# A change to a kernel

A Trainium2 kernel in raw Bass. Each change is traced through the code before it is run; then its result is given, and at the end why.

## The inputs

From the reference program:

~~~python
D_MODEL = 1024
BATCH = 1
SEQ = 1024
DEPTH = 1
PLE_DIM = 256
BRANCH_WIDTH = D_MODEL // 2
HEAD_DIM = 128
RET_HEADS = BRANCH_WIDTH // HEAD_DIM
GDN_HEADS = BRANCH_WIDTH // HEAD_DIM
LRU_WIDTH = BRANCH_WIDTH
LRU_BLOCKS = 8
LRU_C = 8.0
CONV_WIDTH = 4
CHUNK = 64
N_BRANCHES = 3
ROPE_BASE = 10000.0
N_EXPERTS = 64
TOP_K = 8
N_GROUPS = 8
TOPK_GROUPS = 4
EXPERT_FF = 256
SHARED_FF = 256
ROUTED_SCALE = 2.5
MOE_BLOCK = 256
LN_EPS = 1e-5
DN_ALPHA = (2 * DEPTH) ** 0.25
DN_BETA = (8 * DEPTH) ** -0.25
IN_SPLITS = (BRANCH_WIDTH, BRANCH_WIDTH, BRANCH_WIDTH, BRANCH_WIDTH,
             3 * BRANCH_WIDTH, BRANCH_WIDTH, GDN_HEADS, GDN_HEADS,
             LRU_WIDTH, LRU_WIDTH,
             N_BRANCHES * D_MODEL)
D_IN = sum(IN_SPLITS)
kernel_name = 'hybrid_ret_gdn_rglru_moe_deepnorm'
~~~

The reference program's inputs, by name, type and shape:

~~~text
x: float32 [1, 1024, 1024]
p: float32 [1, 1, 1024, 256]
ln_in_g: float32 [1024]
ln_in_b: float32 [1024]
w_in: float32 [1, 1024, 8200]
b_in: float32 [1, 8200]
ret_norm_g: float32 [1, 512]
ret_norm_b: float32 [1, 512]
gdn_conv_w: float32 [1, 4, 1536]
gdn_a_log: float32 [1, 4]
gdn_dt_bias: float32 [1, 4]
gdn_norm_g: float32 [1, 128]
lru_conv_w: float32 [1, 4, 512]
lru_conv_b: float32 [1, 512]
lru_w_r: float32 [1, 8, 64, 64]
lru_b_r: float32 [1, 512]
lru_w_i: float32 [1, 8, 64, 64]
lru_b_i: float32 [1, 512]
lru_lambda: float32 [1, 512]
w_branch: float32 [1, 3, 512, 1024]
w_out: float32 [1, 1024, 1024]
ln1_g: float32 [1, 1024]
ln1_b: float32 [1, 1024]
router_w: float32 [1, 1024, 64]
router_b: float32 [1, 64]
exp_w_gu: float32 [1, 64, 1024, 512]
exp_w_down: float32 [1, 64, 256, 1024]
sh_w_gu: float32 [1, 1024, 512]
sh_w_down: float32 [1, 256, 1024]
ple_w_e: float32 [1, 256, 1024]
ple_w_g: float32 [1, 1024, 1024]
ple_b_g: float32 [1, 1024]
ln2_g: float32 [1, 1024]
ln2_b: float32 [1, 1024]
~~~

## The kernel

This version passes the check below. Parts that the changes do not touch are left out, as marked.

~~~python
import math
from contextlib import ExitStack
import numpy as np
import concourse.bass as bass
from concourse import mybir
F32 = mybir.dt.float32
I32 = mybir.dt.int32
ALU = mybir.AluOpType
ACT = mybir.ActivationFunctionType
AX = mybir.AxisListType
P = 128
SEQ = 1024
D = 1024
NT = SEQ // P
KD = D // P
W = 512
H = 4
CH = W // P
HALF = 512
# ... lines 20 to 26 left out
QD = D // 4
# ... lines 28 to 47 left out
    at = 0
# ... lines 49 to 57 left out
    for last, rows in ((2, 216), (4, 192), (8, 176), (12, 168), (16, 160), (20, 152), (25, 144), (34, 136)):
# ... lines 59 to 65 left out
    at = {r: (i + 0.5) / len(double) for i, r in enumerate(double)}
# ... lines 67 to 72 left out
    at = 0
# ... lines 74 to 81 left out
def constant_table():
    out = np.zeros((P, N_CONSTS), np.float32)
    def put(name, a):
        at, n = CONSTS[name]
        out[:, at:at + n] = np.asarray(a, np.float32).reshape(P, n)
    i = np.arange(P)
    row, col = i[:, None], i[None, :]
# ... lines 89 to 93 left out
        half = slice(lo, lo + HP)
# ... lines 95 to 127 left out
ARENA = 53000
def build(nc, a, out):
    ctx = ExitStack()
    with ctx:
# ... lines 132 to 135 left out
        A = ctx.enter_context(nc.sbuf_tensor("arena", [P, ARENA], F32))
        PS = ctx.enter_context(nc.psum_tensor("banks", [P, 8, 512], F32))
# ... lines 138 to 145 left out
        top = [0]
        def carve(n, at=None):
            at0 = top[0] if at is None else at
            if at is None:
                top[0] += n
            assert at0 + n <= ARENA, (at0, n)
            return A[:, at0:at0 + n]
# ... lines 153 to 157 left out
        def col(name, i, n=1):
            at, _ = COLS[name]
            return cols[:, at + i:at + i + n]
        ident = const("ident")
# ... lines 162 to 164 left out
        hT = carve(KD * SEQ).rearrange("p (k s) -> p k s", k=KD)
        base = top[0]
        def region():
            top[0] = base
        r_w = [nc.alloc_semaphore(name=f"r_w{i}") for i in range(2)]
# ... lines 170 to 172 left out
        h_saved = nc.alloc_semaphore(name="h_saved")
        ret_saved = nc.alloc_semaphore(name="ret_saved")
        pads_in = nc.alloc_semaphore(name="pads_in")
        R_RING = base + 3 * NT * W + CH * SEQ
        PADS = SEQ + 4
        G_RING = base + 3 * CH * PADS + 2 * NT * W
        G_Y = G_RING + 2 * KD * W
        L_RAW = ARENA - CH * PADS - CH * SEQ
        L_YL = ARENA - CH * SEQ
        O_W = ARENA - KD * D
        r_ring = [carve(KD * W, R_RING + i * KD * W).rearrange("p (k n) -> p k n", k=KD) for i in range(2)]
        bias3 = carve(3 * W, R_RING + 2 * KD * W)
        QUNITS = 6
# ... lines 186 to 192 stand in the diff
        wo = [carve(KD * HALF, O_W + j * KD * HALF).rearrange("p (k n) -> p k n", k=KD) for j in range(2)]
        R_GROUPS = (C_RQ, C_RK, C_RV, C_RG, C_LX, C_LG)
        def lay(start, end):
            at = [start]
            def take(n):
                at[0] += n
                assert at[0] <= end, (at[0], end)
# ... lines 200 to 221 left out
        q3, k3, v3 = (tok3(carve(NT * W)) for _ in range(3))
# ... lines 223 to 230 left out
        top[0] += 2 * KD * W + 3 * W
        qr, kr, kd_r, ta, tb = (carve(W) for _ in range(5))
        qTs, kTs, qTd, sT, on_r, yt = (carve(W) for _ in range(6))
        cen = carve(W, R_RING + 2 * KD * W + W)
        sq_r = carve(W, R_RING + 2 * KD * W)
# ... lines 236 to 242 stand in the diff
        db = [qr[:, i * W // 2:(i + 1) * W // 2] for i in range(2)]
        u_tok = [kr[:, i * W // 2:(i + 1) * W // 2] for i in range(2)]
        u_rg = [carve(W, R_RING + 2 * KD * W + i * 2 * W) for i in range(2)]
        assert top[0] <= L_RAW
# ... lines 247 to 252 left out
        r_p, r_cb, r_s, r_t = (sem("r_" + n) for n in ("product", "combined", "weight_sums", "token_sums"))
        (r_job, r_evD, r_evA, r_chain, r_rot, r_tq, r_tk, r_qT, r_kT, r_qTd, r_sc, r_sT, r_dS, r_S,
         r_o, r_var, r_rstd, r_on, r_to, r_yt, r_y) = (sem("r_" + n) for n in (
# ... lines 256 to 266 left out
        def project_channels(pe, wt, bank, ct, half):
            for k in range(KD):
                last = nc.tensor.matmul(PS[:, bank, :], wt[:, k, ct * P:(ct + 1) * P],
                                        hT[:, k, half * HALF:(half + 1) * HALF],
                                        start=(k == 0), stop=(k == KD - 1))
            return last
        def tok_quarter(j, half):
            return hT[:, 4 * j:4 * j + 4, half * HALF:(half + 1) * HALF]
        def in_quarter(wt, c, j, lo, n):
# ... lines 276 to 283 stand in the diff
            return Q_CB + 8 * ((n - Q_AT) // 7) + (1, 2, 3, 4, 6, 7, 8)[(n - Q_AT) % 7]
        def combined(n):
            if n < RG_AT:
                return 9 * (n // 7) + (1, 2, 3, 4, 7, 8, 9)[n % 7]
            return RG_CB + 8 * ((n - RG_AT) // 7) + (1, 2, 3, 4, 6, 7, 8)[n % 7]
        def ret_sync(sp):
# ... lines 290 to 292 left out
            sp.dma_start(r_ring[0], w_cols(R_GROUPS[0], W)).then_inc(r_w[0], 16)
# ... lines 294 to 296 left out
            sp.dma_start(r_ring[1], w_cols(R_GROUPS[1], W)).then_inc(r_w[1], 16)
# ... lines 298 to 308 left out
            for t in range(NT):
                sp.wait_ge(a_aff, t + 1)
                sp.dma_start(h_d[:, t, :], h_in[:, t, :]).then_inc(h_saved, 16)
            for g in range(2, 6):
                if g == 2:
                    sp.wait_ge(r_job, 8)
# ... lines 315 to 333 stand in the diff
                    i = 2 * t + j
                    if i >= 4:
                        pe.wait_ge(a_hT, i - 3)
                    for c in range(4):
                        k = 4 * j + c
                        last = nc.tensor.transpose(PS[:, 4 + i % 4, c * P:(c + 1) * P], h_in[:, t, k * P:(k + 1) * P], ident)
# ... lines 340 to 342 left out
            nc.tensor.transpose(PS[:, 0, 0:2 * KD], gb16, ident[0:2 * KD, 0:2 * KD]).then_inc(a_gbt, 1)
            turn_tile(0)
            pe.wait_ge(r_w[0], 16)
            for j in range(8):
# ... lines 347 to 350 left out
                project_tokens(pe, r_ring[0], j % 2, j).then_inc(r_job, 1)
            def product(n, lhs, rhs, width):
                if n >= 4:
                    pe.wait_ge(r_cb, combined(n - 4))
                for k in range(4):
                    last = nc.tensor.matmul(PS[:, 4 + n % 4, 0:width], lhs(k), rhs(k), start=(k == 0), stop=(k == 3))
                last.then_inc(r_p, 1)
            def seven(n, tok, tsum, wq, wsum, s0, put):
                put(n, tok(0, 0), wq(0, 0))
                pe.wait_ge(r_s, s0 + 2)
# ... lines 361 to 363 left out
                pe.wait_ge(r_s, s0 + 3)
# ... lines 365 to 369 left out
                pe.wait_ge(r_s, s0 + 4)
                put(n + 6, tok(1, 1), wsum(3))
            for g in (1, 2):
                pe.wait_ge(r_w[g % 2], 16 * (g // 2 + 1))
                for i in range(4):
                    rows = slice(i * P, (i + 1) * P)
                    seven(28 * (g - 1) + 7 * i, lambda j, half: tok_quarter(j, half)[:, :, rows], lambda x: RT[x][:, :, rows],
                          lambda c, j: in_quarter(r_ring[g % 2], c, j, 0, W // 2), lambda x: RS[g][x], 4 * (g - 1),
                          lambda n, x, y: product(n, lambda k: x[:, k, :], lambda k: y[:, k, :], W // 2))
            pe.wait_ge(r_w[1], 32)
            for u in range(2):
# ... lines 381 to 399 stand in the diff
                    pe.wait_ge(r_qT, t)
                    pe.wait_ge(r_kT, t)
                for hh in range(H):
                    last = nc.tensor.transpose(PS[:, 2, hh * P:(hh + 1) * P], qr[:, hh * P:(hh + 1) * P], ident)
                last.then_inc(r_tq, 1)
                for hh in range(H):
                    last = nc.tensor.transpose(PS[:, 3, hh * P:(hh + 1) * P], kr[:, hh * P:(hh + 1) * P], ident)
# ... lines 407 to 411 left out
                else:
                    pe.wait_ge(r_cb, RG_CB + 16)
                for hh in range(H):
                    hs = slice(hh * P, (hh + 1) * P)
                    last = nc.tensor.matmul(PS[:, 6, hs], kd_r[:, hs], v3[:, t, hs], start=True, stop=True)
# ... lines 417 to 423 stand in the diff
                    pe.wait_ge(r_sT, t)
                for hh in range(H):
# ... lines 426 to 432 stand in the diff
                    pe.wait_ge(r_S, t)
                    pe.wait_ge(r_on, t)
                for hh in range(H):
                    hs = slice(hh * P, (hh + 1) * P)
                    last = nc.tensor.matmul(PS[:, 5, hs], sT[:, hs], v3[:, t, hs], start=True, stop=(t == 0))
# ... lines 438 to 454 stand in the diff
                act.dma_start(gb16[i * KD:(i + 1) * KD, :], a[name].rearrange("(k p) -> k p", p=P)).then_inc(a_gb16, 16)
            act.wait_ge(a_gbt, 1)
            nc.scalar.activation(gb_col, PS[:, 0, 0:2 * KD], ACT.Copy).then_inc(a_gbt, 1)
            act.wait_ge(a_gbt, 2)
            for i in range(2 * NT):
                t, j = i // 2, i % 2
                act.wait_ge(a_tp, i + 1)
                for c in range(4):
                    k = 4 * j + c
                    last = nc.scalar.activation(hT[:, k, t * P:(t + 1) * P], PS[:, 4 + i % 4, c * P:(c + 1) * P], ACT.Identity,
                                                bias=gb_col[:, KD + k:KD + k + 1], scale=gb_col[:, k:k + 1])
# ... lines 466 to 469 left out
                if i == 5:
                    act.dma_start(cst[:, P:N_CONSTS], a["consts"][:, P:N_CONSTS]).then_inc(a_par, 16)
# ... lines 472 to 489 stand in the diff
                    ysl = yr[:, 2 * u + c, half * HALF:(half + 1) * HALF]
                    nc.scalar.activation(ysl, ysl, ACT.Silu, bias=col("b_rg", 2 * u + c)).then_inc(r_evA, 1)
            def turned(t):
                act.wait_ge(r_tq, t + 1)
                if t:
                    act.wait_ge(r_sc, t)
                    act.wait_ge(r_qTd, t)
# ... lines 497 to 508 stand in the diff
                for hh in range(H):
                    hs = slice(hh * P, (hh + 1) * P)
# ... lines 511 to 516 stand in the diff
            W1, W2, W3, W4 = QW_SUMS[u]
            v.wait_ge(g_w[u % 2], 16 * (u // 2 + 1))
            for x in which:
                if x == 1:
                    nc.vector.tensor_tensor(W1, wq(1, 0), wq(1, 1), ALU.add).then_inc(r_s, 1)
                elif x == 2:
                    v.wait_ge(r_s, Q_WS + 4 * u + 1)
                    nc.vector.tensor_tensor(W2, W1, wq(0, 0), ALU.subtract).then_inc(r_s, 1)
                elif x == 3:
                    nc.vector.tensor_tensor(W3, wq(0, 0), wq(1, 0), ALU.subtract).then_inc(r_s, 1)
                else:
                    v.wait_ge(r_s, Q_WS + 4 * u + 2)
                    nc.vector.tensor_tensor(W4, wq(0, 1), W2, ALU.subtract).then_inc(r_s, 1)
        def ret_vector(v):
            def evacuate(job):
                t = job
                v.wait_ge(r_job, job + 1)
                nc.vector.tensor_tensor(q3[:, t, :], PS[:, job % 2, :], bias3[:, 0:W], ALU.add).then_inc(r_evD, 1)
# ... lines 535 to 562 left out
            def weight_sums(s0, wq, dst):
                nc.vector.tensor_tensor(dst[0], wq(1, 0), wq(1, 1), ALU.add).then_inc(r_s, 1)
                v.wait_ge(r_s, s0 + 1)
                nc.vector.tensor_tensor(dst[1], dst[0], wq(0, 0), ALU.subtract).then_inc(r_s, 1)
                nc.vector.tensor_tensor(dst[2], wq(0, 0), wq(1, 0), ALU.subtract).then_inc(r_s, 1)
                v.wait_ge(r_s, s0 + 2)
                nc.vector.tensor_tensor(dst[3], wq(0, 1), dst[1], ALU.subtract).then_inc(r_s, 1)
            def token_sums():
                v.wait_ge(h_saved, 16 * NT)
                v.wait_ge(a_hT, 2 * NT)
                nc.vector.tensor_tensor(RT[0], tok_quarter(0, 1), tok_quarter(0, 0), ALU.subtract).then_inc(r_t, 1)
                v.wait_ge(r_t, 1)
                nc.vector.tensor_tensor(RT[1], tok_quarter(1, 1), RT[0], ALU.subtract).then_inc(r_t, 1)
                nc.vector.tensor_tensor(RT[2], tok_quarter(1, 1), tok_quarter(0, 1), ALU.subtract).then_inc(r_t, 1)
                v.wait_ge(r_t, 2)
                nc.vector.tensor_tensor(RT[3], tok_quarter(1, 0), RT[1], ALU.subtract).then_inc(r_t, 1)
            def token_weight_sums(g):
                v.wait_ge(r_w[g % 2], 16 * (g // 2 + 1))
# ... lines 581 to 583 left out
            def rg_weight_sums():
                v.wait_ge(r_w[1], 32)
                for u in range(2):
                    weight_sums(8 + 4 * u, lambda c, j: in_quarter(r_ring[1], c, j, 2 * u * P, P), RGS[u])
            def adder(n, at):
                def add(idx, need, dst, src, other=None):
                    v.wait_ge(r_p, n + idx + 1)
                    v.wait_ge(r_cb, at + need)
                    width = W if n >= RG_AT else W // 2
                    psum = PS[:, 4 + (n + idx) % 4, 0:width]
                    nc.vector.tensor_tensor(dst, src, psum if other is None else other, ALU.add).then_inc(r_cb, 1)
# ... lines 595 to 598 left out
                def out(c, half):
                    return (k3, v3)[g - 1][:, i + 4 * half, c * W // 2:(c + 1) * W // 2]
# ... lines 601 to 610 left out
            def rg_unit(u):
                n, at = RG_AT + 7 * u, RG_CB + 8 * u
                add = adder(n, at)
                def out(c, half):
                    return yr[:, 2 * u + c, half * HALF:(half + 1) * HALF]
                v.wait_ge(r_p, n + 1)
                nc.vector.tensor_copy(out(0, 1), PS[:, 4 + n % 4, :]).then_inc(r_cb, 1)
                add(1, 1, u_rg[u], out(0, 1))
                add(2, 1, out(0, 0), out(0, 1))
                add(3, 2, out(1, 0), u_rg[u])
                add(4, 4, out(1, 1), out(1, 0))
                add(4, 4, u_rg[u], u_rg[u])
                add(5, 5, out(1, 0), out(1, 0))
                add(6, 6, out(0, 1), u_rg[u])
# ... lines 625 to 642 left out
            v.wait_ge(r_evD, 8)
            v.wait_ge(r_cb, RG_CB)
            def rotate(t):
# ... lines 646 to 650 left out
                for src, dst in ((q3, qr), (k3, kr)):
# ... lines 652 to 658 left out
                    nc.vector.tensor_tensor(a4[:, :, 1, :], x4[:, :, 1, :], cb, ALU.mult)
                    nc.vector.tensor_tensor(b4[:, :, 0, :], x4[:, :, 1, :], sb_, ALU.mult)
                    link(nc.vector.tensor_tensor(b4[:, :, 1, :], x4[:, :, 0, :], sb_, ALU.mult))
# ... lines 662 to 675 stand in the diff
                    v.wait_ge(r_dS, t + 1)
                    for hh in range(H):
                        hs = slice(hh * P, (hh + 1) * P)
                        if t == 0:
                            last = nc.vector.tensor_copy(S_r[1][:, hs], PS[:, 6, hs])
                        else:
                            last = nc.vector.scalar_tensor_tensor(S_r[(t + 1) % 2][:, hs], S_r[t % 2][:, hs],
                                                                  GAMMA[hh] ** P, PS[:, 6, hs], ALU.mult, ALU.add)
                    link(last)
# ... lines 685 to 690 stand in the diff
                link(nc.vector.tensor_reduce(mean, heads(PS[:, 5, :]), AX.X, ALU.add))
                link(nc.vector.tensor_scalar(mean, mean, 1.0 / P, None, ALU.mult))
# ... lines 693 to 702 stand in the diff
            nc.gpsimd.memset(nhalf, -0.5).then_inc(a_rstd, 1)
            pool.wait_ge(a_rstd, 1)
# ... lines 705 to 710 left out
            for t in range(NT):
# ... lines 712 to 715 left out
                pool.wait_ge(r_yt, t + 1)
                pool.wait_ge(r_evA, 8)
# ... lines 718 to 745 left out
        top[0] = base + QT * PADS
# ... lines 747 to 750 left out
        top[0] = G_Y
# ... lines 752 to 760 left out
        top[0] = mark
# ... lines 762 to 768 left out
        S = [X[:, i, :] for i in range(2)]
# ... lines 770 to 775 left out
        ORDER = (1, 0, 2)
        PAIRS = KD // 2
        UNITS = PAIRS * 3
        def mix_weights(sp, slot, i):
            n, cs = ORDER[i // PAIRS], slice(i % PAIRS * 2 * P, (i % PAIRS + 1) * 2 * P)
            sp.dma_start(slot[:, 0:KD * 2 * P].rearrange("p (k c) -> p k c", k=KD), wmg_v[n][:, :, cs]).then_inc(m_wg[i % 2], 16)
            sp.dma_start(slot[:, KD * 2 * P:M_SLOT].rearrange("p (k c) -> p k c", k=CH), wbr_v[n][:, :, cs]).then_inc(m_wb[i % 2], 16)
        top[0] = CONSTS["rmask"][0]
# ... lines 784 to 825 left out
        def gdn_sync(sp):
# ... lines 827 to 835 left out
            def lru_out(c):
# ... lines 837 to 839 left out
                sp.dma_start(y_d["lru"][:, c, :], yl[:, c, :]).then_inc(l_st[c % 2], 16)
            for u in range(2, QUNITS):
                sp.wait_ge(r_p, Q_AT + 7 * (u - 1))
# ... lines 843 to 846 left out
            sp.wait_ge(r_p, Q_AT + 7 * (QUNITS - 1) + 4)
# ... lines 848 to 853 left out
            sp.wait_ge(r_p, Q_ALL)
# ... lines 855 to 864 left out
        def gdn_tensor(pe):
            def lru_gates(c):
                pe.wait_ge(l_xc, 2 * c + 2)
                if c == 0:
                    pe.wait_ge(l_par, 64)
                    pe.wait_ge(r_yt, NT)
# ... lines 871 to 876 left out
            def beta_alpha_squares(c):
# ... lines 878 to 881 left out
                for half in range(2):
                    nc.tensor.matmul(PS[64 * half:64 * half + 8, 2, :], wba[:, c, :], hT[:, c, half * HALF:(half + 1) * HALF],
# ... lines 884 to 886 left out
                last.then_inc(g_rows, 1)
            def q_product(u, o, w, tok):
# ... lines 889 to 894 stand in the diff
            def gate_job(j):
                if j < 2:
                    pe.wait_ge(r_cb, q_freed(Q_ALL - 3 + j))
                else:
# ... lines 899 to 905 stand in the diff
                def wq(c, j):
                    return in_quarter(q_slot[u % 2], c, j, 0, P)
                pe.wait_ge(g_w[u % 2], 16 * (u // 2 + 1))
                q_product(u, 0, wq(0, 0), tok_quarter(0, 0))
                if u >= 2:
                    beta_alpha_squares(2 * u - 3)
                q_product(u, 1, wq(0, 1), tok_quarter(1, 0))
                if 1 <= u <= CH:
                    lru_gates(u - 1)
                pe.wait_ge(r_s, Q_WS + 4 * u + 2)
                pe.wait_ge(r_t, Q_TS + 2)
# ... lines 917 to 923 left out
                pe.wait_ge(r_s, Q_WS + 4 * u + 3)
                pe.wait_ge(r_t, Q_TS + 3)
                q_product(u, 4, W3, T3)
                pe.wait_ge(r_t, Q_TS + 4)
# ... lines 928 to 930 left out
                pe.wait_ge(r_s, Q_WS + 4 * u + 4)
# ... lines 932 to 937 left out
            nc.tensor.transpose(PS[0:2 * NT * H, 2, P:2 * P], row_cols, ident).then_inc(p_rt, 1)
# ... lines 939 to 1077 left out
            gate_product(pe, 0, 2, quarter(wm[0], 0, 1), tokens(1, 0))
            out_rows(NT - 1)
            pe.wait_ge(c_on, NT)
        def gdn_scalar(act):
            def evacuate(j):
                act.wait_ge(g_job, j + 1)
                act.wait_ge(l_y, CH)
                nc.scalar.activation(yg[:, j // 2, j % 2 * HALF:(j % 2 + 1) * HALF], PS[:, j % 2, :], ACT.Silu,
                                     bias=col("b_gg", j // 2)).then_inc(g_ev, 1)
# ... lines 1087 to 1092 stand in the diff
                act.wait_ge(r_cb, Q_CB + 8 * (c // 2) + (8, 7)[c % 2])
                if n == 0:
                    act.wait_ge(ret_saved, 16)
# ... lines 1096 to 1100 left out
                nc.scalar.activation(raw[:, c, 0:3], col("b_qkv", c).broadcast_to([P, 3]), ACT.Copy, scale=-1.0)
                nc.scalar.activation(ctmp[n % 2], raw[:, c, 3:3 + SEQ], ACT.Identity, bias=bsum[:, c:c + 1],
                                     scale=col("gdn_w", QT * 3 + c)).then_inc(g_tap, 1)
# ... lines 1104 to 1109 left out
            def lru_tap(c):
                if c == 0:
                    act.wait_ge(r_evA, 24)
                else:
                    act.wait_ge(l_in, c)
                nc.scalar.activation(conv_out[c], raw_l[:, c, 3:3 + SEQ], ACT.Identity, bias=col("lru_cb", c),
                                     scale=col("lru_w", 12 + c)).then_inc(l_xc, 1)
            def lru_rates(c):
# ... lines 1118 to 1121 left out
                for i in range(4):
                    g, half = i // 2, i % 2
                    act.wait_ge(l_gate, 4 * c + i + 1)
                    nc.scalar.activation((rg, ig)[g][:, half * HALF:(half + 1) * HALF], PS[:, 4 + i, :],
                                         ACT.Sigmoid, bias=col(("lru_br", "lru_bi")[g], c)).then_inc(l_gev, 1)
# ... lines 1127 to 1132 left out
                nc.scalar.activation(raw_l[:, c, 0:SEQ], rg, ACT.Square).then_inc(l_a, 1)
# ... lines 1134 to 1137 left out
            for u in range(QUNITS):
# ... lines 1139 to 1146 left out
                if 1 <= u <= CH:
                    act.wait_ge(l_in, u)
                    nc.scalar.activation(raw_l[:, u - 1, 0:SEQ], raw_l[:, u - 1, 0:SEQ], ACT.Sqrt).then_inc(l_sq, 1)
# ... lines 1150 to 1182 left out
            def turned(i):
                act.wait_ge(i_T, i - BY_BLOCK + 1)
                nc.scalar.activation(Xt[:, i % NT, :], PS[:, i % 2, :], ACT.Copy).then_inc(i_Td, 1)
# ... lines 1186 to 1214 left out
                    act.wait_ge(c_ss, t)
                nc.scalar.activation(sq, PS[:, (1, 6)[t % 2], :], ACT.Square).then_inc(c_sq, 1)
# ... lines 1217 to 1223 stand in the diff
            nc.vector.memset(unit, 0.0).then_inc(g_one, 1)
            v.wait_ge(g_one, 1)
# ... lines 1226 to 1229 left out
            link(nc.vector.tensor_scalar(lam, col("lru_lam", 0, CH), -1.0, None, ALU.mult))
            softplus_start(v, link, lam, sp_l, CH, l_z)
# ... lines 1232 to 1235 left out
            nc.vector.tensor_tensor(bsum, bsum, col("b_qkv", 0, QT), ALU.mult).then_inc(g_tap, 1)
# ... lines 1237 to 1249 left out
            def q_add(u, o, need, dst, src):
                n = Q_AT + 7 * u + o
                v.wait_ge(r_p, n + 1)
                v.wait_ge(r_cb, Q_CB + 8 * u + need)
                nc.vector.tensor_tensor(dst, src, PS[:, q_bank(n), :], ALU.add).then_inc(r_cb, 1)
# ... lines 1255 to 1283 left out
            def lru_scan(c):
# ... lines 1285 to 1288 left out
                nc.vector.tensor_tensor(yl[:, c, :], yl[:, c, :], conv_out[c], ALU.mult).then_inc(l_y, 1)
# ... lines 1290 to 1326 left out
            def factors():
                nc.vector.tensor_scalar(ngc, gcC, -1.0, None, ALU.mult)
                link(nc.vector.tensor_scalar(by_tile(rq), rn[:, :, 0:H], float(P) ** -0.5, None, ALU.mult))
# ... lines 1330 to 1335 stand in the diff
            v.wait_ge(r_t, Q_TS + 2)
            nc.vector.tensor_tensor(T4, tok_quarter(1, 0), T2, ALU.subtract).then_inc(r_t, 1)
# ... lines 1338 to 1531 left out
        BS = [carve(2 * P).rearrange("p (k c) -> p k c", k=2) for _ in range(4)]
# ... lines 1533 to 1541 left out
        WS = [take(4 * P).rearrange("p (k c) -> p k c", k=4) for _ in range(4)]
# ... lines 1543 to 1552 left out
        def quarter(ap, i, j):
# ... lines 1554 to 1594 left out
        def mix_tensor(pe):
            S1, S2, S3, S4 = WS
# ... lines 1597 to 1638 left out
        def mix_scalar(act):
# ... lines 1640 to 1643 left out
            for i in range(UNITS):
# ... lines 1645 to 1653 left out
                for q, (c, half) in enumerate(BLOCKS):
                    act.wait_ge(m_dve, 7 * i + (2, 4, 6, 7)[q])
                    nc.scalar.activation(sg[c, half], sg[c, half], ACT.Sigmoid,
                                         bias=col("b_mg", ORDER[i // PAIRS] * KD + i % PAIRS * 2 + c)).then_inc(m_act, 1)
                act.wait_ge(m_b, 7 * i + 1)
                nc.scalar.activation(br[0, 1], PS[:, 4 + 7 * i % 4, :], ACT.Copy).then_inc(m_bc, 1)
        def weight_sums(v, i, which):
            w = wm[i % 2]
            S1, S2, S3, S4 = WS
# ... lines 1663 to 1668 left out
            if which in (2, 4):
                v.wait_ge(m_s, 4 * i + which // 2)
            nc.vector.tensor_tensor(dst, x, y, op).then_inc(m_s, 1)
        def branch_weight_sums(v, i):
            w = wb[i % 2]
            S1, S2, S3, S4 = BS
# ... lines 1675 to 1677 left out
            nc.vector.tensor_tensor(S1, branch_quarter(w, 1, 0), branch_quarter(w, 1, 1), ALU.add).then_inc(m_bs, 1)
            v.wait_ge(m_bs, 4 * i + 1)
            nc.vector.tensor_tensor(S2, S1, branch_quarter(w, 0, 0), ALU.subtract).then_inc(m_bs, 1)
            nc.vector.tensor_tensor(S3, branch_quarter(w, 0, 0), branch_quarter(w, 1, 0), ALU.subtract).then_inc(m_bs, 1)
            v.wait_ge(m_bs, 4 * i + 2)
            nc.vector.tensor_tensor(S4, branch_quarter(w, 0, 1), S2, ALU.subtract).then_inc(m_bs, 1)
        def branch_token_sums(v, b, which=(1, 2, 3, 4)):
# ... lines 1685 to 1701 left out
        def mix_vector(v):
# ... lines 1703 to 1711 left out
            for i in range(UNITS):
                if i == 2:
                    v.wait_ge(m_clear, 1)
                def add(idx, dst, src):
                    v.wait_ge(m_p, 3 if i == 0 and idx == 1 else 7 * i + idx + 1)
                    nc.vector.tensor_tensor(dst, src, PS[:, (7 * i + idx) % 4, :], ALU.add).then_inc(m_dve, 1)
# ... lines 1718 to 1737 left out
                def branch_add(idx, dst, src):
                    v.wait_ge(m_b, 7 * i + idx + 1)
                    nc.vector.tensor_tensor(dst, src, PS[:, 4 + (7 * i + idx) % 4, :], ALU.add).then_inc(m_bd, 1)
# ... lines 1741 to 1778 left out
        with nc.Block() as block:
# ... lines 1780 to 1853 left out
            PPAIRS = NT // 2
# ... lines 1855 to 1900 left out
            O_IDX = (0, 2, 4, 1, 3, 5, 6)
# ... lines 1902 to 1971 left out
            def _(sp):
                sp.wait_ge(m_clear, 1)
                sp.wait_ge(h_saved, 16 * NT)
# ... lines 1975 to 2068 left out
            def _(pe):
# ... lines 2070 to 2092 left out
                def out_product(i, at):
                    n, idx = 7 * i + at, O_IDX[at]
# ... lines 2095 to 2173 left out
                nc.tensor.matmul(PS[0:1, 3, 2 * P:3 * P], e_col[:, 3:4], ident, start=True, stop=True).then_inc(e_rows, 1)
# ... lines 2175 to 2443 left out
            def _(v):
# ... lines 2445 to 2471 left out
                def out_ops(i, at):
                    idx = O_IDX[at]
                    def hs(c, half):
# ... lines 2475 to 2479 left out
                    if idx in (0, 4, 5):
                        if idx == 0:
                            v.wait_ge(o_u, i + 1)
                        for c, half in {0: ((0, 0),), 4: ((1, 1), (0, 1)), 5: ((1, 0),)}[idx]:
                            nc.vector.scalar_tensor_tensor(hs(c, half), hs(c, half), ALPHA, ps, ALU.mult, ALU.add).then_inc(o_res, 1)
                        if idx == 5:
                            ready(9)
                            nc.vector.tensor_tensor(hs(1, 0), hs(1, 0), o_u2, ALU.add).then_inc(o_res, 1)
                    elif idx == 2:
                        ready(1)
                        nc.vector.tensor_tensor(hs(0, 0), hs(0, 0), ps, ALU.add).then_inc(o_res, 1)
                    elif idx == 1:
                        nc.vector.tensor_tensor(o_sum, o_sum, ps, ALU.add).then_inc(o_res, 1)
                        ready(5)
                        nc.vector.tensor_tensor(hs(0, 1), hs(0, 1), o_sum, ALU.add).then_inc(o_res, 1)
# ... lines 2495 to 2708 left out
                def turn(rows, r, lo, n):
                    x = by_k(xT[r % 2], width(r))[:, :, lo:lo + 32 * n].rearrange("p c (g i) -> p g c i", i=32)
                    src = rows[r % 2][:, 0:n * QD].rearrange("p (g c j) -> p g c j", g=n, j=32)
# ... lines 2712 to 2720 left out
                for g in range(PU):
                    u, s = g // PPAIRS, pu[g % 2]
                    first, last = g % PPAIRS == 0, g % PPAIRS == PPAIRS - 1
# ... lines 2724 to 2754 left out
                def y_half(r, out, gate, n, c, bank):
# ... lines 2756 to 2768 left out
                    src = PS[0:n, bank + 1, :] if n > 64 else PS[64:64 + n, bank, :]
# ... lines 2770 to 2835 left out
            def _(pool):
                for t in range(NT):
                    rstd_tile(pool, rstd, mv, t, o_stat, o_rstd, 0)
                for q in range(4):
                    half, f = q // 2, q % 2
                    hs = hid[:, f, half * HALF:(half + 1) * HALF]
# ... lines 2842 to 2951 left out
        at, n = COLS[name]
# ... lines 2953 to 2971 left out
    before = np.broadcast_to(np.arange(NG)[None, :] < np.arange(NG)[:, None], (NT, NG, NG))
# ... lines 2973 to 2989 left out
~~~

## The check

Each version is built for the chip and then run in the instruction-level simulator with its race detector on. The run must end, and the outputs must be finite and agree with the reference within bounds. A version can fail by a data race, a semaphore race, a deadlock, NaN or inf, wrong values, a read of memory that it has not written, or a refusal by the build. The simulator fills memory that was never written with NaN and refuses most reads of bytes that still belong to an earlier tile.

## Change 1, to the kernel above

~~~diff
--- before.py
+++ after.py
@@ -186,7 +186,7 @@
         q_slot = [carve(KD * 2 * P, R_RING + i * KD * 2 * P).rearrange("p (k n) -> p k n", k=KD) for i in range(2)]
         QT_SUMS = [carve(4 * HALF, G_RING + i * 4 * HALF).rearrange("p (k s) -> p k s", k=4) for i in range(4)]
         QW_SUMS = [[carve(4 * P, at + i * 4 * P).rearrange("p (k n) -> p k n", k=4) for i in range(4)]
-                   for at in (base + 4 * PADS, base + 8 * PADS, base + 10 * PADS, base + 8 * PADS, base + 10 * PADS, L_RAW)]
+                   for at in (base + 2 * NT * W, base + 4 * PADS, base + 10 * PADS, base + 8 * PADS, base + 10 * PADS, L_RAW)]
         gg_w = carve(KD * W, G_RING).rearrange("p (k n) -> p k n", k=KD)
         raw_l = carve(CH * PADS, L_RAW).rearrange("p (c s) -> p c s", c=CH)
         yl = carve(CH * SEQ, L_YL).rearrange("p (c s) -> p c s", c=CH)
@@ -236,7 +236,9 @@
         S_r = [carve(W) for _ in range(2)]
         temps_end = top[0]
         stat4 = carve(3 * H)
-        RT = [carve(4 * HALF, L_RAW + i * 4 * HALF).rearrange("p (k s) -> p k s", k=4) for i in range(4)]
+        RT = [carve(4 * HALF, L_RAW + i * 4 * HALF).rearrange("p (k s) -> p k s", k=4) for i in (2, 0, 1, 3)]
+        LS = [carve(W, at).rearrange("p (k n) -> p k n", k=4) for at in (top[0], R_RING + 2 * KD * W + 2 * W)]
+        assert top[0] + W <= L_RAW
         RS = {1: [carve(2 * W, temps_end - 8 * W + i * 2 * W).rearrange("p (k n) -> p k n", k=4) for i in range(4)],
               2: [yr.rearrange("p c s -> p (c s)")[:, i * 2 * W:(i + 1) * 2 * W].rearrange("p (k n) -> p k n", k=4) for i in range(4)]}
         RGS = [[carve(W, temps_end - 8 * W + (4 * u + i) * W).rearrange("p (k n) -> p k n", k=4) for i in range(4)] for u in range(2)]
@@ -276,8 +278,13 @@
             return wt[:, 4 * j:4 * j + 4, lo + c * n:lo + (c + 1) * n]
         RG_AT = 2 * 4 * 7
         RG_CB = 2 * 4 * 9
-        Q_AT, Q_CB, Q_WS, Q_TS = RG_AT + 2 * 7, RG_CB + 2 * 8, 16, 4
+        L_AT, L_CB, L_WS = RG_AT + 2 * 7, RG_CB + 2 * 8, 16
+        Q_AT, Q_CB, Q_WS, Q_TS = L_AT + 4 * 7, L_CB + 4 * 8, L_WS + 4 * 4, 4
         Q_ALL = Q_AT + 7 * QUNITS
+        def l_quarter(u, c, j):
+            return in_quarter(r_ring[u // 2], c, j, u % 2 * 2 * P, P)
+        def l_out(u, c, half):
+            return ((q3, k3), (q3, k3))[c][half][:, 2 * u + c, :]
         def q_bank(n):
             return (0, 1, 3)[(n - Q_AT) % 3]
         def q_freed(n):
@@ -315,19 +322,15 @@
                 else:
                     sp.wait_ge(r_p, (28, 56, 70)[g - 3])
                 sp.dma_start(r_ring[g % 2], w_cols(R_GROUPS[g], W)).then_inc(r_w[g % 2], 16)
-            sp.wait_ge(r_job, 16)
+            sp.wait_ge(r_p, L_AT + 14)
             for u in range(2):
                 sp.dma_start(q_slot[u], w_cols(C_QKV + 2 * u * P, 2 * P)).then_inc(g_w[u], 16)
             sp.wait_ge(r_y, NT)
             sp.dma_start(y_d["ret"], yr).then_inc(ret_saved, 16)
         def ret_tensor(pe):
             def freed(job):
-                if job < 0:
-                    return
-                if job < 8:
+                if job >= 0:
                     pe.wait_ge(r_evD, job + 1)
-                else:
-                    pe.wait_ge(r_evA, job + 1)
             def turn_tile(t):
                 pe.wait_ge(a_h, t + 1)
                 for j in range(2):
@@ -381,19 +384,32 @@
                 seven(RG_AT + 7 * u, tok_quarter, lambda x: RT[x],
                       lambda c, j: in_quarter(r_ring[1], c, j, 2 * u * P, P), lambda x: RGS[u][x], 8 + 4 * u,
                       lambda n, x, y: product(n, lambda k: y[:, k, :], lambda k: x[:, k, :], HALF))
-            def lru_quarter(t, quarter):
-                job = 8 + 2 * t + quarter // 2
-                g, j, k0 = 3 + job // 8, job % 8, quarter % 2 * CH
-                if k0 == 0:
-                    if j == 0:
-                        pe.wait_ge(r_w[g % 2], 16 * (g // 2 + 1))
-                    freed(job - 2)
-                for k in range(k0, k0 + CH):
-                    last = nc.tensor.matmul(PS[:, job % 2, :], r_ring[g % 2][:, k, (j // 2) * P:(j // 2 + 1) * P],
-                                            hT[:, k, (j % 2) * HALF:(j % 2 + 1) * HALF],
-                                            start=(k == 0), stop=(k == KD - 1))
-                if k0:
-                    last.then_inc(r_job, 1)
+            def lru_steps(first, end):
+                for step in range(first, end):
+                    n, k = divmod(step, 4)
+                    u, idx = divmod(n, 7)
+                    if k == 0:
+                        if idx == 0 and u % 2 == 0:
+                            pe.wait_ge(r_w[u // 2], 48)
+                        if n < 2:
+                            pe.wait_ge(r_evD, 7 + n)
+                        else:
+                            pe.wait_ge(r_cb, combined(L_AT + n - 2))
+                        if idx in (1, 3, 6):
+                            pe.wait_ge(r_s, L_WS + 4 * u + {1: 2, 3: 3, 6: 4}[idx])
+                    w = (l_quarter(u, 0, 0), LS[1], l_quarter(u, 0, 1), l_quarter(u, 1, 0), LS[0], l_quarter(u, 1, 1), l_quarter(u, 0, 1))[idx]
+                    tok = (tok_quarter(0, 0), RT[1], tok_quarter(1, 0), RT[2], RT[0], RT[3], tok_quarter(1, 1))[idx]
+                    last = nc.tensor.matmul(PS[:, n % 2, :], w[:, k, :], tok[:, k, :], start=(k == 0), stop=(k == 3))
+                    if k == 3:
+                        last.then_inc(r_p, 1)
+            def turned_out(t):
+                pe.wait_ge(r_on, t + 1)
+                if t:
+                    pe.wait_ge(r_yt, t)
+                for hh in range(H):
+                    hs = slice(hh * P, (hh + 1) * P)
+                    last = nc.tensor.transpose(PS[:, 7, hs], on_r[:, hs], ident)
+                last.then_inc(r_to, 1)
             def tile_in(t):
                 pe.wait_ge(r_rot, t + 1)
                 if t:
@@ -417,7 +433,7 @@
                 last.then_inc(r_dS, 1)
             tile_in(0)
             for t in range(NT):
-                lru_quarter(t, 0)
+                lru_steps(14 * t, 14 * t + 4)
                 pe.wait_ge(r_qT, t + 1)
                 pe.wait_ge(r_kT, t + 1)
                 if t:
@@ -426,7 +442,9 @@
                     hs = slice(hh * P, (hh + 1) * P)
                     last = nc.tensor.matmul(PS[:, 4, hs], kTs[:, hs], qTs[:, hs], start=True, stop=True)
                 last.then_inc(r_sc, 1)
-                lru_quarter(t, 1)
+                if t:
+                    turned_out(t - 1)
+                lru_steps(14 * t + 4, 14 * t + 8)
                 pe.wait_ge(r_sT, t + 1)
                 if t:
                     pe.wait_ge(r_qTd, t + 1)
@@ -438,17 +456,11 @@
                     if t:
                         last = nc.tensor.matmul(PS[:, 5, hs], qTd[:, hs], S_r[t % 2][:, hs], start=False, stop=True)
                 last.then_inc(r_o, 1)
-                lru_quarter(t, 2)
+                lru_steps(14 * t + 8, 14 * t + 12)
                 if t + 1 < NT:
                     tile_in(t + 1)
-                lru_quarter(t, 3)
-                pe.wait_ge(r_on, t + 1)
-                if t:
-                    pe.wait_ge(r_yt, t)
-                for hh in range(H):
-                    hs = slice(hh * P, (hh + 1) * P)
-                    last = nc.tensor.transpose(PS[:, 7, hs], on_r[:, hs], ident)
-                last.then_inc(r_to, 1)
+                lru_steps(14 * t + 12, 14 * t + 14)
+            turned_out(NT - 1)
         def ret_scalar(act):
             act.dma_start(ident, a["consts"][:, 0:P]).then_inc(a_id, 16)
             for i, name in enumerate(("ln_in_g", "ln_in_b")):
@@ -472,18 +484,22 @@
                     act.dma_start(cols, a["cols"]).then_inc(a_par, 16)
             act.wait_ge(a_par, 32)
             act.wait_ge(pads_in, 144)
-            def lru_evacuate(job):
-                g, j = 3 + job // 8, job % 8
-                half = (j % 2) * HALF
-                act.wait_ge(r_job, job + 1)
-                if g == 4:
-                    if j == 0:
-                        act.wait_ge(h_saved, 16 * NT)
-                    nc.scalar.activation(raw_l[:, j // 2, 3 + half:3 + half + HALF], PS[:, job % 2, :],
-                                         ACT.Identity, bias=col("b_lx", j // 2)).then_inc(r_evA, 1)
+            def lru_moved(u, c, half):
+                ch, need = 2 * u + c, 3
+                if u == 1 and c == 1 and half:
+                    need = 4
+                elif u >= 2:
+                    need = 4 if u == 2 else 6
+                act.wait_ge(r_p, L_AT + 21 + need + 1)
+                act.wait_ge(r_cb, L_CB + 8 * min(u, 2) + 8)
+                if u == 3:
+                    act.wait_ge(r_cb, L_CB + 24 + {(0, 0): 3, (0, 1): 8, (1, 0): 7, (1, 1): 5}[c, half])
+                if u < 2:
+                    nc.scalar.activation(raw_l[:, ch, 3 + half * HALF:3 + (half + 1) * HALF], l_out(u, c, half),
+                                         ACT.Identity, bias=col("b_lx", ch)).then_inc(r_evA, 1)
                 else:
-                    nc.scalar.activation(yl[:, j // 2, half:half + HALF], PS[:, job % 2, :],
-                                         ACT.Gelu_apprx_tanh, bias=col("b_lg", j // 2)).then_inc(r_evA, 1)
+                    nc.scalar.activation(yl[:, ch - CH, half * HALF:(half + 1) * HALF], l_out(u, c, half),
+                                         ACT.Gelu_apprx_tanh, bias=col("b_lg", ch - CH)).then_inc(r_evA, 1)
             for u in range(2):
                 for c, half, done in ((0, 0, 3), (1, 1, 5), (1, 0, 7), (0, 1, 8)):
                     act.wait_ge(r_cb, RG_CB + 8 * u + done)
@@ -497,12 +513,7 @@
                 nc.scalar.activation(qTs, PS[:, 2, :], ACT.Copy).then_inc(r_qT, 1)
                 act.wait_ge(r_tk, t + 1)
                 nc.scalar.activation(kTs, PS[:, 3, :], ACT.Copy).then_inc(r_kT, 1)
-            turned(0)
-            for t in range(NT):
-                lru_evacuate(8 + 2 * t)
-                if t + 1 < NT:
-                    turned(t + 1)
-                lru_evacuate(9 + 2 * t)
+            def tile_out(t):
                 act.wait_ge(r_to, t + 1)
                 if t:
                     act.wait_ge(r_y, t)
@@ -511,6 +522,22 @@
                     last = nc.scalar.activation(yt[:, hs], PS[:, 7, hs], ACT.Identity,
                                                 bias=col("ret_b", hh), scale=col("ret_g", hh))
                 last.then_inc(r_yt, 1)
+            turned(0)
+            for t in range(NT):
+                if t:
+                    tile_out(t - 1)
+                if t + 1 < NT:
+                    turned(t + 1)
+            for u in range(2):
+                for c in range(2):
+                    for half in range(2):
+                        lru_moved(u, c, half)
+            for c in range(2):
+                for half in range(2):
+                    lru_moved(2, c, half)
+            tile_out(NT - 1)
+            for c, half in ((1, 1), (0, 0), (1, 0), (0, 1)):
+                lru_moved(3, c, half)
         def q_weight_sums(v, u, which):
             def wq(c, j):
                 return in_quarter(q_slot[u % 2], c, j, 0, P)
@@ -662,14 +689,67 @@
                     nc.vector.tensor_tensor(d4[:, :, 0, :], a4[:, :, 0, :], b4[:, :, 0, :], ALU.subtract)
                     link(nc.vector.tensor_tensor(d4[:, :, 1, :], a4[:, :, 1, :], b4[:, :, 1, :], ALU.add))
                 nc.vector.tensor_tensor(heads(kd_r), heads(kr), per_head(const("rkdec")), ALU.mult).then_inc(r_rot, 1)
+            def lru_weight_sums(u, which):
+                S1, S2 = LS
+                v.wait_ge(r_w[u // 2], 48)
+                for x in which:
+                    if x == 1:
+                        if u:
+                            v.wait_ge(r_p, L_AT + 7 * (u - 1) + 5)
+                        nc.vector.tensor_tensor(S1, l_quarter(u, 1, 0), l_quarter(u, 1, 1), ALU.add).then_inc(r_s, 1)
+                    elif x == 2:
+                        v.wait_ge(r_s, L_WS + 4 * u + 1)
+                        if u:
+                            v.wait_ge(r_p, L_AT + 7 * (u - 1) + 2)
+                        else:
+                            v.wait_ge(r_cb, L_CB)
+                        nc.vector.tensor_tensor(S2, S1, l_quarter(u, 0, 0), ALU.subtract).then_inc(r_s, 1)
+                    elif x == 3:
+                        nc.vector.tensor_tensor(l_quarter(u, 1, 0), l_quarter(u, 0, 0), l_quarter(u, 1, 0),
+                                                ALU.subtract).then_inc(r_s, 1)
+                    else:
+                        v.wait_ge(r_s, L_WS + 4 * u + 2)
+                        v.wait_ge(r_p, L_AT + 7 * u + 3)
+                        nc.vector.tensor_tensor(l_quarter(u, 0, 1), l_quarter(u, 0, 1), S2, ALU.subtract).then_inc(r_s, 1)
+            def lru_added(u, idx):
+                n, at = L_AT + 7 * u + idx, L_CB + 8 * u
+                def add(need, dst, src):
+                    v.wait_ge(r_p, n + 1)
+                    v.wait_ge(r_cb, at + need)
+                    nc.vector.tensor_tensor(dst, src, PS[:, (n - L_AT) % 2, :], ALU.add).then_inc(r_cb, 1)
+                def out(c, half):
+                    return l_out(u, c, half)
+                if idx == 0:
+                    v.wait_ge(r_p, n + 1)
+                    v.wait_ge(r_cb, at)
+                    v.wait_ge(r_rot, 2 * u + 1)
+                    nc.vector.tensor_copy(out(0, 0), PS[:, (n - L_AT) % 2, :]).then_inc(r_cb, 1)
+                elif idx == 1:
+                    add(1, out(0, 1), out(0, 0))
+                elif idx == 2:
+                    add(2, out(0, 0), out(0, 0))
+                elif idx == 3:
+                    v.wait_ge(r_rot, 2 * u + 2)
+                    add(2, out(1, 0), out(0, 1))
+                elif idx == 4:
+                    add(4, out(1, 1), out(1, 0))
+                    add(4, out(0, 1), out(0, 1))
+                elif idx == 5:
+                    add(5, out(1, 0), out(1, 0))
+                else:
+                    add(6, out(0, 1), out(0, 1))
             rotate(0)
-            for u in range(2):
-                rg_unit(u)
+            rg_unit(0)
+            lru_weight_sums(0, (1,))
+            rg_unit(1)
+            lru_weight_sums(0, (2, 3))
             for t in range(NT):
+                u, odd = t // 2, t % 2
                 v.wait_ge(r_qT, t + 1)
                 if t:
                     v.wait_ge(r_o, t)
                 nc.vector.tensor_tensor(qTd, qTs, const("rqdec"), ALU.mult).then_inc(r_qTd, 1)
+                lru_added(u, 3 if odd else 0)
                 v.wait_ge(r_sc, t + 1)
                 nc.vector.tensor_tensor(sT, PS[:, 4, :], const("rmask"), ALU.mult).then_inc(r_sT, 1)
                 if t + 1 < NT:
@@ -685,6 +765,9 @@
                     last = nc.vector.memset(stat4[:, 0:1], 0.0)
                     last.then_inc(r_S, 1)
                     v.wait_ge(r_S, t + 1)
+                if odd:
+                    lru_added(u, 4)
+                if t + 1 < NT:
                     rotate(t + 1)
                 v.wait_ge(r_o, t + 1)
                 mean, var, rs = stat4[:, 0:H], stat4[:, H:2 * H], stat4[:, 2 * H:3 * H]
@@ -693,10 +776,19 @@
                 link(nc.vector.tensor_tensor(heads(cen), heads(PS[:, 5, :]), per_head(mean), ALU.subtract))
                 link(nc.vector.tensor_tensor(sq_r, cen, cen, ALU.mult))
                 nc.vector.tensor_reduce(var, heads(sq_r), AX.X, ALU.add).then_inc(r_var, 1)
+                if not odd:
+                    lru_added(u, 1)
+                lru_added(u, 5 if odd else 2)
                 v.wait_ge(r_rstd, 2 * (t + 1))
                 if t:
                     v.wait_ge(r_to, t)
                 nc.vector.tensor_tensor(heads(on_r), heads(cen), per_head(rs), ALU.mult).then_inc(r_on, 1)
+                if odd:
+                    lru_added(u, 6)
+                    if u < 3:
+                        lru_weight_sums(u + 1, (1, 2, 3))
+                else:
+                    lru_weight_sums(u, (4,))
                 if t == NT - 2:
                     q_weight_sums(v, 0, (1, 2, 3, 4))
         def ret_gpsimd(pool):
@@ -889,6 +981,8 @@
                 n = Q_AT + 7 * u + o
                 if n >= Q_AT + 3:
                     pe.wait_ge(r_cb, q_freed(n - 3))
+                elif n < Q_AT + 2:
+                    pe.wait_ge(r_cb, Q_CB - 1 + n - Q_AT)
                 for k in range(4):
                     last = nc.tensor.matmul(PS[:, q_bank(n), :], w[:, k, :], tok[:, k, :], start=(k == 0), stop=(k == 3))
                 last.then_inc(r_p, 1)
@@ -899,7 +993,6 @@
                     pe.wait_ge(g_ev, j - 1)
                 pe.wait_ge(g_w[2], 32)
                 project_channels(pe, gg_w, j % 2, j // 2, j % 2).then_inc(g_job, 1)
-            pe.wait_ge(r_evA, 24)
             T1, T2, T3, T4 = QT_SUMS
             for u in range(QUNITS):
                 W1, W2, W3, W4 = QW_SUMS[u]
@@ -1087,6 +1180,8 @@
             def first_copied(u):
                 act.wait_ge(r_p, Q_AT + 7 * u + 1)
                 act.wait_ge(r_cb, Q_CB + 8 * u)
+                if u == 0:
+                    act.wait_ge(r_evA, 24)
                 nc.scalar.activation(raw[:, 2 * u, 3 + HALF:3 + SEQ], PS[:, q_bank(Q_AT + 7 * u), :], ACT.Copy).then_inc(r_cb, 1)
             def first_tap(n):
                 c = CONVS[n]
@@ -1217,7 +1312,7 @@
         def gdn_vector(v):
             link = chained(v, g_chain)
             T1, T2, T3, T4 = QT_SUMS
-            v.wait_ge(r_job, 24)
+            v.wait_ge(r_p, Q_AT)
             nc.vector.tensor_tensor(T1, tok_quarter(0, 1), tok_quarter(0, 0), ALU.subtract).then_inc(r_t, 1)
             v.wait_ge(r_t, Q_TS + 1)
             nc.vector.tensor_tensor(T2, tok_quarter(1, 1), T1, ALU.subtract).then_inc(r_t, 1)
@@ -1330,6 +1425,7 @@
                 nc.vector.scalar_tensor_tensor(rq2, rq, 1.0 / P, rq, ALU.mult, ALU.mult)
                 v.wait_ge(g_exp, 3)
                 nc.vector.scalar_tensor_tensor(nf_g, f_b, -1.0, egc, ALU.mult, ALU.mult).then_inc(g_fac, 1)
+            v.wait_ge(r_evA, 24)
             q_added(0, 1)
             nc.vector.tensor_tensor(T3, tok_quarter(1, 1), tok_quarter(0, 1), ALU.subtract).then_inc(r_t, 1)
             q_added(0, 2)
~~~

### Trace

1. Hunks in diff order.
 - `QW_SUMS`: slots 0 and 1 move to base+8192 and base+4112.
 - `RT` is permuted to slots (2, 0, 1, 3) above `L_RAW`. `LS` is new: one piece at `top[0]`, one at R_RING+9216.
 - Constants L_AT, L_CB, L_WS are added, and Q_* shifts. `l_quarter` and `l_out` are new; outputs land in q3 and k3.
 - `ret_sync`: the q_slot loads wait on r_p instead of r_job.
 - `ret_tensor`: `lru_quarter` becomes `lru_steps` on banks 0 and 1. `turned_out` (bank 7) moves one tile later.
 - `ret_scalar`: `lru_evacuate` becomes `lru_moved`, SBUF to SBUF, into raw_l and yl.
 - `ret_vector`: adds `lru_weight_sums` and `lru_added`.
 - gdn: waits on r_cb, r_evA and r_p change.

2. Constants. RG_AT=56 and RG_CB=72, so L_AT=70, L_CB=88, L_WS=16, Q_AT=98, Q_CB=120, Q_WS=32. `combined(70)` gives 72+8*2+1=89=L_CB+1. `lru_added` makes 1,1,1,1,2,1,1 increments, 8 a unit, matching the tuple (1,2,3,4,6,7,8). Four units give 32, so Q_CB=120 agrees. The r_s waits are L_WS+4u+2, +3 and +4, and the sums are issued in the order 1,2,3, then 4. These agree.

3. Is the seven-product algebra right? Product 0 is A11·B11. Product 1 is S2·T2 (`LS[1]`, `RT[1]`), product 2 A12·B21, product 3 S3·T3 (in place in `l_quarter(u, 1, 0)`, with `RT[2]`), product 4 S1·T1, product 5 A22·T4, product 6 S4·B22. T4 is B21−T2, so product 5 is added. Outputs: (0,0)=P0+P2; (0,1)=P0+P1+P4+P6; (1,0)=P0+P1+P3+P5; (1,1)=P0+P1+P3+P4. This is the Winograd form, and the `add` calls give exactly these. Values close.

4. Can the chain deadlock? Steps per tile are 14, or 3.5 products.
 - Tile 0: products 0, 1, 2 and half of 3. Product 2 waits r_cb≥89, the copy of product 0, issued by Vector before sT. Half 3 waits r_cb≥90, which Vector issues after r_o 1, which PE has already produced.
 - Tile 1: product 3 ends, and the Vector's `lru_added(u, 3)` comes after qTd. Product 4's first half waits for add 2, done in tile 0. Product 5 waits for add 3; product 6 waits for add 4, issued before `rotate`, and for r_s 20, issued at the end of tile 0.
 - Next unit: product 0 waits for add 5 and product 1 for add 6. Its `turned_out` waits r_on, issued earlier.
 - Tile 7: `turned_out(7)` follows all steps. Scalar reaches `tile_out(7)` after moves whose need is at most product 4 of unit 3. No cycle appears.

5. In-place weights. W4 overwrites `l_quarter(u, 0, 1)` after `v.wait_ge(r_p, L_AT + 7 * u + 3)`, so product 2 has read it. W3 overwrites `l_quarter(u, 1, 0)` on Vector after S1 read it; only product 3 uses it on PE, guarded by r_s. LS[0] is rewritten after product 4 of the previous unit and LS[1] after product 1. LS[1] shares bytes with `u_rg[1]`; the wait `r_cb, L_CB` closes that.

6. `QW_SUMS[0]` at base+8192 is v3 tiles 0 to 3, written on Vector at t=6. Vector has by then passed r_o 7, after PE's reads of those tiles. Closed. The q_slot loads cover ring 0 after r_p 84, the end of units 0 and 1; Vector's reads there precede those products through r_s. Closed.

7. PSUM. Product 0 waits r_evD 7, product 1 waits 8, later ones `combined(n-2)` on the same bank. Q product 98 (bank 0) waits r_cb 119, which is add 5 of unit 3 on bank 0; product 99 waits 120. Closed.

8. Next, the Scalar moves against RT. L_RAW=53000−4112−4096=44792 and L_YL=48904, so offsets from L_RAW are: raw_l 0..4112, yl 4112..8208. RT slots are 2048 columns each: RT[1] 0..2048, RT[2] 2048..4096, RT[0] 4096..6144, RT[3] 6144..8192. The slots and the destinations are out of step by 16 columns.

9. raw_l moves. Channel 3, half 1 covers 3084+3+512=3599 to 4111, entering RT[0] at 4096; the code raises its need to 4, past product 4, RT[0]'s last reader. The other raw_l moves lie below 4096 and need 3, past products 1 and 3. Closed.

10. yl moves for u=2. Channels 0 and 1 go to yl[0], yl[1]. Channel 1, half 1 covers 4112+1024+512=5648 to 6160. RT[3] begins at 6144. So 16 columns, 6144..6160, are RT[3], k=0, s=0..15. Who reads those last? Product 5 of unit 3, `tok = ... RT[3]`, n=26, k=0, which signals r_p=L_AT+27.

11. What does `lru_moved(2, 1, 1)` wait for? `need = 4 if u == 2 else 6`, so `act.wait_ge(r_p, L_AT + 21 + need + 1)` is r_p≥L_AT+26: product 4 has finished, product 5 need not have. The other wait is r_cb≥L_CB+24, the end of unit 2. The `u == 3` wait does not apply.

12. Could an earlier Scalar wait order it anyway? The loop's last `tile_out(6)` waits r_to 7, raised in tile 7 by `turned_out(6)`, before steps 102..106; those hold product 4's last half and product 5's first half. `tile_out(NT - 1)`, which waits r_to 8 after all products, is issued after the move. In the other direction, product 5 waits only `combined(L_AT+24)`, a Vector add; nothing on PE waits for the move. So the PE read of RT[3] and the Scalar Gelu write of the same 16 columns on all partitions are unordered. The Trainium skill's overview says engines run in parallel and synchronize only through semaphores.

13. Does the u=3 group share the fault? Its need is 6, so r_p≥L_AT+28, past every RT reader. Its r_cb values 3, 8, 7, 5 match the last adds of each output. Closed.

14. Remaining: `first_copied` and gdn_vector now wait r_evA 24, which is 8 from rg plus 16 moves. gdn_vector's T1 waits r_p Q_AT, past all ring-1 readers on PE. Where `QW_SUMS[1]` is first filled, relative to moves that read k3, is in omitted lines and is left undecided.

15. Ranking. Algebra, counts and progress hold, and timing would usually let product 5's k=0 read win, so values may well be right. But the write of yl[1] columns 512..1023 against product 5's RT[3] read has no ordering on any schedule, so the race detector should report a data race in SBUF. Nothing earlier in the trace fails.

Verdict before the run: it fails with a data race (chance of passing: 10 in 100).

### Result

The version failed with a data race.

~~~text
RaceCondition: Single-core race (core 0)
WRITE(arena) without proper synchronization with prior op READ(arena) which is PE instruction #718, but this WRITE is only synchronized with PE instructions through #717.
Prior Instruction I-1200 :  PE Matmult wait:S[r_combined]>=116 out=[dt.float32@banks_set:[[4096, 128], [1, 512]]] in=[dt.float32@arena_set+50936:[[53000, 128], [1, 512]], dt.float32@arena_set+34258:[[53000, 128], [1, 128]]] start_tensor_calc=True stop_tensor_calc=False tile_size=(128, 128) tile_position=(0, 0) 
Current Instruction I-4177 : ACT Activation wait:S[r_combined]>=112 out=[dt.float32@arena_set+50440:[[53000, 128], [1, 512]]] in=[dt.float32@arena_set+18002:[[53000, 128], [1, 512]], dt.float32@arena_set+2974:[[53000, 128], [1, 1]], 1, 0] func=ActivationFunctionType.Gelu_apprx_tanh  update:S[r_evA]++1
~~~

## Trying a fix

Steps 10 to 12 found it: product 5 of unit 3 reads RT[3] at arena+50936 as PE #718, while `lru_moved(2, 1, 1)` writes arena+50440 to 50951, ordered only through #717. That one move needs r_p L_AT+27; the other RT overlaps already have their counts.

~~~diff
--- before.py
+++ after.py
@@ -490,5 +490,5 @@
                     need = 4
                 elif u >= 2:
-                    need = 4 if u == 2 else 6
+                    need = 4 + c * half if u == 2 else 6
                 act.wait_ge(r_p, L_AT + 21 + need + 1)
                 act.wait_ge(r_cb, L_CB + 8 * min(u, 2) + 8)
~~~

Only c = half = 1 of unit 2 now waits for r_p L_AT+27, raised after product 5 has read RT[3]. That product ends in tile 7's third group of steps, which needs neither `tile_out(7)` nor a later move, so no cycle arises. The counts and space stay as they were. The remaining risk is a race hidden so far, such as the first fill of `QW_SUMS[1]` over k3 in left-out lines. Chance of passing: 80 in 100.

The patched version passed the check.

The run confirms that with r_p L_AT+27 for unit 2's last move the version passes; the patched version was not run on a chip. The patch cures the fault and adds no order to the other moves. It gives up only the overlap of that one Gelu with product 5 of unit 3. The left-out first fill of `QW_SUMS[1]`, named as a risk, brought no failure.

## Why change 1 failed

The deciding rule is the Trainium skill's overview: engines run in parallel and synchronize only through semaphores. Before the change, `RT` was last read by the rg products, and `act.wait_ge(r_job, job + 1)` waited for a PE job issued after them.

A chip has the same unordered pair: if the Gelu write lands first, product 5 multiplies wrong tokens (not run).

The trace in hindsight. Steps 10 to 12 decided it and hold. Step 13 holds as well: the unit 3 moves wait for L_AT+28, one product more than `RT` needs, since product 6 reads `tok_quarter(1, 1)` and not `RT`. Step 14 left the first fill of `QW_SUMS[1]` open on left-out lines; the patched version keeps that placement and passed, so the check found no fault there, which says nothing further about a chip.

To carry over. When a buffer is kept live longer and results are written over it, compute the column range of every write and see that it is ordered, by a wait of its own or by one that already stands, after the last read of the bytes it touches, including those in a slot overlapped by only a few columns because the two layouts start at different offsets.
